# A change to a kernel

A Trainium2 kernel in raw Bass. Each change is traced through the code before it is run; then its result is given, and at the end why.

## The inputs

From the reference program:

~~~python
D_MODEL = 1024
BATCH = 1
SEQ = 512
DEPTH = 1
ROPE_THETA = 10000.0
NORM_EPS = 1e-6
Q_BLOCK = 128
DIFF_HEADS = 4
DIFF_HEAD_DIM = 64
DIFF_V_DIM = 2 * DIFF_HEAD_DIM
DIFF_WIDTH = DIFF_HEADS * DIFF_V_DIM
DIFF_QK_COLS = DIFF_HEADS * 2 * DIFF_HEAD_DIM
MLA_HEADS = 4
MLA_NOPE = 128
MLA_ROPE = 64
MLA_V = 128
MLA_Q_RANK = 384
MLA_KV_RANK = 256
MLA_WIDTH = MLA_HEADS * MLA_V
SPLIT_SIZES = (DIFF_QK_COLS, DIFF_QK_COLS, DIFF_WIDTH, DIFF_WIDTH,
               MLA_Q_RANK, MLA_KV_RANK, MLA_ROPE, MLA_WIDTH,
               D_MODEL, D_MODEL)
IN_COLS = sum(SPLIT_SIZES)
GRID_W = 64
CTX_LEN = 256
N_MIXERS = 2
N_HY_LAYERS = (DEPTH + N_MIXERS - 1) // N_MIXERS
N_ML_LAYERS = DEPTH // N_MIXERS
EPS = 1e-6
SHORT_W = 3
HY_EMB_BANDS = 16
HY_EMB_DIM = 1 + 2 * HY_EMB_BANDS
HY_FILTER_WIDTH = 64
HY_MAX_DECAY = math.log(1e-2) / 0.3
HY_MIN_DECAY = math.log(1e-2) / 1.5
ML_INNER = 2 * D_MODEL
ML_HEADS = 4
ML_HEAD_DIM = ML_INNER // ML_HEADS
ML_QKV_BLOCK = 4
def setup_inputs(seed=0):
    out = dict(first_inputs(seed))
    for name, value in second_inputs(seed + 1).items():
        if name != "x":
            out[name + "_2"] = value
    return out
def setup_inputs(seed=0):
    import zlib
    import numpy as np
    out = dict(_drawn_inputs(seed))
    spreads = {}
    factors = {'diff_lambda_q1': 8.0,
     'diff_lambda_k1': 5.835,
     'diff_lambda_q2': 200.0,
     'diff_lambda_k2': 2.683,
     'diff_subln': 4.235,
     'mla_q_norm': 8.0,
     'mla_kv_norm': 8.0,
     'mod_b_2': 3.383,
     'norm_g_2': 8.0,
     'final_g_2': 19.799,
     'hy_b_in_2': 8.0,
     'hy_sc_b_2': 8.0,
     'hy_f_b1_2': 8.0,
     'hy_f_b2_2': 7.698,
     'hy_f_b3_2': 7.082,
     'hy_freq_2': 8.0,
     'hy_b_out_2': 200.0,
     'ffn_conv_b_2': 59.027}
    for name, (base, spread) in spreads.items():
        noise = np.random.default_rng([zlib.crc32(name.encode()), seed]).standard_normal(out[name].shape)
        drawn = base * np.exp(spread * noise) if base else spread * noise
        out[name] = jnp.asarray(drawn.astype(out[name].dtype))
    for name, factor in factors.items():
        out[name] = (out[name] * factor).astype(out[name].dtype)
    return out
~~~

## The kernel

This version passes the check below. Parts that the changes do not touch are left out, as marked.

~~~python
from contextlib import ExitStack
import math
import numpy as np
import concourse.bass as bass
from concourse import mybir
F32 = mybir.dt.float32
BF16 = mybir.dt.bfloat16
F32R = mybir.dt.float32r
I32 = mybir.dt.int32
ALU = mybir.AluOpType
ACT = mybir.ActivationFunctionType
AX = mybir.AxisListType
P = 128
SEQ, D = 512, 1024
TT = SEQ // P
KD = D // P
NORM_EPS = 1e-6
HEADS = 4
HALF = 32
UNITS = 2 * HEADS
# ... lines 21 to 27 left out
ROWS, COLS = SEQ // 64, 64
# ... lines 29 to 33 left out
NF = SEQ // RES
# ... lines 35 to 39 left out
SLOT = 4096
LINE = 128
# ... lines 42 to 54 stand in the diff
PI_3 = float(np.float32(TWO_PI - PI_1 - PI_2))
ROUNDER = 1.5 * 2.0 ** 23
# ... lines 57 to 59 left out
for _name, _n in (("ident", P), ("norm_in", KD), ("norm_g1", KD), ("norm_g2", KD), ("q_norm", KQ), ("kv_norm", KKV),
                  ("hy_b_in", 24), ("hy_sc_w", 72), ("hy_sc_b", 24), ("conv_w", 9 * KF), ("conv_b", KF),
                  ("mod_b", MOD_TILES), ("minus_t", TT), ("f_b", 3), ("freq", 1), ("subln", 1)):
# ... lines 63 to 67 left out
for _name, _n in (("pos_emb", SEQ), ("f_w1", FW), ("f_w2", FW), ("f_w3", 2 * FW)):
# ... lines 69 to 77 left out
(C_DQ, C_DK, C_DV, C_LAT0, C_LAT1, C_DGATE, C_UQ, C_UKV, C_MGATE, C_GD0, C_GD1, C_GM0, C_GM1,
# ... lines 79 to 85 left out
BY_TOKENS = (C_DQ, C_DK, C_DV, C_LAT0, C_LAT1, C_DGATE, C_MGATE, C_WO0, C_WO1, C_HYO, C_HYO + 1)
LAT_W = (Q_RANK + KV_RANK + 2 * HALF) // 2
PIECE = SLOT // 4
NET_AFTER = (2, 4, 7)
PIECES = 4
# ... lines 91 to 97 stand in the diff
        if name not in sems:
            sems[name] = ctx.enter_context(nc.semaphore(name))
        return sems[name]
    with ctx:
# ... lines 102 to 114 left out
        def part(ap):
            pitch, n = ap.ap[0]
            first, column = divmod(ap.offset, pitch)
            a, b, twin = next(x for x in twins[ap.tensor.name] if x[0] <= column < x[1])
            return bass.AP(twin, first * (b - a) + column - a, [[b - a, n]] + [list(x) for x in ap.ap[1:]])
        x_sb = sb_twice("x_sb", [P, TT, D])
        hT = sb_twice("hT", [P, KD, SEQ])
        ring = sb_twice("ring", [P, RING, SLOT])
        mod_g = sb("mod_g", [P, 2, D])
        row = sb_twice("row", [P, D])
# ... lines 125 to 127 left out
        stat = sb("stat", [P, 96])
# ... lines 129 to 131 left out
        modc = sb("modc", [P, MOD_TILES])
        arena = sb_twice("arena", [P, 111 * 256], [(256 * a, 256 * b) for a, b in ((0, 44), (54, 70), (70, 111))])
        bank = [ctx.enter_context(nc.psum_tensor(f"bank{i}", [P, 512], F32))[:, :] for i in range(8)]
        def at(kb, n, tiles=None):
            ap = arena[:, int(kb * 256):int(kb * 256) + n]
            return ap if tiles is None else ap.rearrange("p (a b) -> p a b", a=tiles)
# ... lines 138 to 152 left out
        cqT = at(91, KQ * SEQ, KQ)
        ckv_low = at(89, 4096, KKV)[:, :, 0:SEQ]
        ckvT = at(71, KKV * SEQ, KKV)
        roped = [at(75, 2048, TT), at(83, 2048, TT)]
        kr2 = at(83, TT * P, TT)
        qr = at(85, 1024, TT)
# ... lines 159 to 165 stand in the diff
        probs1 = [at(54, 1280), at(59, 1280)]
        probs2 = at(64, 1280)
# ... lines 168 to 170 left out
        sgd = at(91, KD * SEQ, KD)
        sgm = at(32, KD * SEQ, KD)
        junk = at(54, D)
        x_norm = at(16, TT * D, TT)
        norm_row = at(48, D)
        fout = at(0, 2 * D)
        wout = [at(8, D), at(24, D)]
        wout_high = [at(12, D), at(28, D)]
        abs_sum = [at(70, 512), at(52, 512)]
        deltas = at(58, D)
        bias_row = at(107, D)[0:1, :]
        norm_half = [at(79, 512)[0:1, :], row[0:1, SEQ:D]]
# ... lines 183 to 187 left out
        h3T = row[:, 0:SEQ]
        rope_tmp = row[:, SEQ:D]
        fwd_tab = at(75, 1024, 8)
        inv_tab = at(79, 1024, 8)
# ... lines 192 to 197 left out
        x0c = at(0, KD * SEQ, KD)
# ... lines 199 to 222 left out
        MHALF, ONE, NLAM, RNORM, SUBLN = 64, 68, 69, 78, 86
        def st(c, n=1, parts=P):
            return stat[0:parts, c:c + n]
        def chunk(c):
            return ring[:, slot_of(c), :]
        def chunk_landed(eng, c, more=0):
            i = sum(slot_of(b) == slot_of(c) for b in range(C_DK, c + 1))
            eng.wait_ge(sem(f"chunk_landed{slot_of(c)}"), 16 * i + more)
# ... lines 231 to 240 left out
        FIRST_GATE = len(pieces)
        pieces += [(C_GD0, j, "fill_done", j + 5) for j in range(4)]
        pieces += [((C_GD1, C_GM0, C_GM1)[j // 4], j % 4, "gate_done", j + 1) for j in range(12)]
        FIRST_PD = len(pieces)
# ... lines 245 to 313 left out
        cq_low = chunk(C_UQ)[:, KQ * UQ_W:KQ * UQ_W + KQ * SEQ].rearrange("p (k t) -> p k t", k=KQ)
# ... lines 315 to 322 left out
        def _(sp):
            for m in range(TT):
                sp.dma_start(x_sb[:, m, :], x_d[m * P:(m + 1) * P, :]).then_inc(sem(f"x_in{m}"), 16)
            def load_chunk(c):
                before = [b for b in range(c) if slot_of(b) == slot_of(c)]
                if before:
                    name, count = chunk_used[before[-1]]
                    sp.wait_ge(sem(name), count)
                n = {C_UQ: KQ * UQ_W, C_UKV: KKV * UKV_W}.get(c, SLOT)
# ... lines 332 to 338 stand in the diff
            for c in range(C_DK, C_HYO + 2):
                if c != C_FOUT:
                    load_chunk(c)
                if c == C_WO0:
                    sp.wait_ge(sem("merge_done"), KD)
                    sp.dma_start(fout, stream_d[C_FOUT][:, 0:2 * D]).then_inc(sem("fout_in"), 16)
            for m in range(TT):
                sp.dma_start(x_sb[:, m, :], spill_d[m * P:(m + 1) * P, :]).then_inc(sem(f"x_in{m}"), 16)
            load_chunk(C_UP)
            load_chunk(C_UP + 1)
            with nc.sync.Fori(0, 7, 2) as past:
                for t in range(2):
                    c = C_UP + 2 + t
                    sp.wait_ge(sem("up_done"), 4 * past + 4 * (t + 1))
                    sp.dma_start(chunk(c), stream_d[past + c]).then_inc(sem(f"chunk_landed{slot_of(c)}"), 16)
            for c in range(C_UP + 10, N_CHUNKS):
                load_chunk(c)
            for m in range(TT):
                sp.wait_ge(sem("y_ready"), m + 1)
                sp.dma_start(out_d[m * P:(m + 1) * P, 512:D], out_tok[m][:, 512:D]).then_inc(sem("y_stored"), 16)
            sp.wait_ge(sem("y_stored"), 32 * TT)
        @block.tensor
        def _(pe):
            held = {}
            def take(b, name, count):
                if b in held and held[b] != (name, count):
                    pe.wait_ge(sem(held[b][0]), held[b][1])
                held[b] = (name, count)
# ... lines 367 to 580 left out
            def fill(u, qs=range(PIECES), last=True):
# ... lines 582 to 600 left out
                else:
                    pe.wait_ge(sem("piece_low"), FIRST_GATE + u - 4 + 1)
# ... lines 603 to 606 left out
            def values(u, between=None):
# ... lines 608 to 614 left out
                def weigh(i):
# ... lines 616 to 619 left out
                    product(bank[7][:, i * P:(i + 1) * P],
                            [(pT[i % 2][:, j * P:(j + 1) * P], v[:, j, h * P:(h + 1) * P])
                             for j in range(i + 1)]).then_inc(sem("pv_done"), 1)
# ... lines 623 to 634 left out
            def turn_output(u):
                pe.wait_ge(sem("o_ready"), u + 1)
# ... lines 637 to 689 left out
            for i in range(2 * KD):
                o = ((qT, kT), (qn, dv))[i // KD]
                d = i % KD
                if d == 0:
                    pe.wait_ge(sem("oT_low"), (HEADS, UNITS)[i // KD])
                if i % 2 == 0:
                    pe.wait_ge(sem("piece_low"), FIRST_PD + i // 2 + 1)
# ... lines 697 to 701 left out
            def abs_norm(n):
# ... lines 703 to 705 left out
                nc.tensor.matmul(bank[b][0:1, :], st(ONE), abs_sum[n], start=True, stop=True).then_inc(sem("norm_done"), 1)
# ... lines 707 to 777 left out
            def taps_spectrum(c):
# ... lines 779 to 784 left out
                take(1, "spec_copied", 2 * i + 1)
                transform(1, [table(2)], even, odd)
                take(0, "spec_read", i + 1)
                transform(0, [table(0)], even, odd)
                take(2, "spec_copied", 2 * i + 2)
                transform(2, [table(1), table(3)], even, odd)
                take(3, "spec_read", i + 1)
                transform(3, [table(1), minus_3], odd, even)
            def z_spectrum(c):
                pe.wait_ge(sem("zT_out"), 2 * c + 2)
                z = lambda res: zT[:, res, c * CH:(c + 1) * CH]
                for b, res in ((1, 2), (0, 0), (3, 3), (2, 1)):
                    take(b, "spec_read", Z_SPEC[c] + 1)
                    transform(b, [table(res)], z, z)
            def turn_normed(tag, src, k, banks):
# ... lines 800 to 804 left out
                take(b, f"{tag}_high", k + 1)
                turn(b, [src[:, m, k * P:(k + 1) * P] for m in range(TT)]).then_inc(sem(f"{tag}_turned"), 1)
            pe.wait_ge(sem("tables_in"), 32)
            taps_spectrum(0)
            def second_spectrum():
                pe.wait_ge(sem("n2_full"), KD)
                taps_spectrum(1)
# ... lines 812 to 826 stand in the diff
            first_tiles(FIRST_HYZ, x_low, 4, "hyz_done", "n2", lambda i: ("hyz_conv", i + 1),
# ... lines 828 to 832 left out
            def turn_z(c):
                pe.wait_ge(sem("z_ready"), c + 1)
                take(7, "zT_out", c + 1)
                z = z_buf[c % 2].rearrange("p (m r) -> p r m", r=RES)
                turn(7, [z[:, res, :] for res in range(RES)]).then_inc(sem("z_turned"), 1)
            def inverse(i):
                c, cs = i // 2, slice(i % 2 * P, (i % 2 + 1) * P)
                if i == 0:
                    pe.wait_ge(sem("tables_in"), 48)
                pe.wait_ge(sem("spec_read"), Z_SPEC[c] + 1)
                b = inverse_bank(i)
                take(b, "y_out", i + 1)
                for res in range(RES):
                    ins = product(bank[b][:, res * NF:(res + 1) * NF],
                                  [(uv_block(c, P_BLOCK[res])[:, cs], inv_tab[:, res, :]),
                                   (uv_block(c, Q_BLOCK[res])[:, cs], inv_tab[:, RES + res, :])])
# ... lines 849 to 855 stand in the diff
            for c in (1, 2):
# ... lines 857 to 914 left out
            first = PIECES + 8
# ... lines 916 to 931 left out
        def _(act):
            def wait(name, count):
                act.wait_ge(sem(name), count)
            def copy(out, in_):
                return nc.scalar.activation(out, in_, ACT.Copy)
            def split_high(p, past=0):
                if p < PIECES:
                    wait(f"first_landed{p}", 16)
                else:
                    chunk_landed(act, pieces[p][0], 4 * past)
                if p >= PIECES:
                    name, count = piece_done(p - PIECES)
                    wait(name, 2 * past + count)
                low, high = piece_parts(p)
                copy(part(high), low).then_inc(sem("piece_high"), 1)
            squares = [0]
            def square(x, c, name, i, scratch=junk):
# ... lines 949 to 951 left out
                assert squares[0] == squares_at(name, i)
                nc.scalar.activation(scratch[:, 0:x.shape[1]], x, ACT.Square, accum_out=st(c)).then_inc(sem("squares_done"), 1)
# ... lines 954 to 957 left out
            split_high(0)
            split_high(1)
            for k in range(KD):
                wait("n1_turned", k + 1)
# ... lines 962 to 969 stand in the diff
            def net_out(i):
# ... lines 971 to 984 left out
            def qk_out(i):
                wait("qk_turned", i + 1)
                if i < 4:
                    ins = nc.scalar.activation(qT[:, i, :], bank[i], ACT.Identity, scale=-DIFF_SCALE)
# ... lines 989 to 1016 stand in the diff
            for m in range(TT):
                square(lat[:, m, 0:Q_RANK], SS_L + m, "lat", 2 * m, cqT[:, 0, :])
# ... lines 1019 to 1028 stand in the diff
            dgate_out(0)
            dgate_out(1)
            for i in range(KQ + KKV):
# ... lines 1032 to 1037 left out
                    ins = nc.scalar.activation(part(cqT[:, i, :]), b, ACT.Identity, scale=sm("q_norm", i))
                else:
# ... lines 1040 to 1053 stand in the diff
                if h == 1:
                    for b in range(2):
# ... lines 1056 to 1062 left out
            def exps(u, maps=(0, 1)):
                latent = u >= HEADS
                base = 32 * (u % 2)
                for a in maps[0:1] if latent else maps:
# ... lines 1067 to 1071 left out
                    for i in range(TT):
# ... lines 1073 to 1075 left out
                        nc.scalar.activation(p, bank[b][:, c:c + n], ACT.Exp, bias=sums[:, base + 4 * a + i:base + 4 * a + i + 1],
                                             scale=-1.0,
                                             accum_out=sums[:, base + 8 + 4 * a + i:base + 9 + 4 * a + i]).then_inc(sem("exp_out"), 1)
            def output_squares(u):
# ... lines 1080 to 1083 left out
                for m in range(TT):
                    ins = nc.scalar.activation(o_sq[:, m, :], o[:, m, :], ACT.Square, accum_out=st(c + m))
# ... lines 1086 to 1089 left out
            def probs_out(u):
                for i in range(TT):
                    n = 4 * u + i
                    wait("p_turned", n + 1)
                    if n >= 2:
                        wait("pv_done", n - 1)
                    copy(pT[i % 2][:, 0:(i + 1) * P], bank[5 + i % 2][:, 0:(i + 1) * P]).then_inc(sem("pT_out"), 1)
            def output_out(u):
# ... lines 1098 to 1104 left out
                nc.scalar.activation(kT[:, u, :], bank[6], ACT.Identity, scale=st(SUBLN))
                nc.scalar.activation(part(qT[:, u, :]), bank[6], ACT.Identity, scale=st(SUBLN)).then_inc(sem("oT_out"), 1)
            for m in range(2):
                split_high(FIRST_MGATE + m)
            mv_out(0)
            exps(0, (0,))
            split_high(FIRST_MGATE + 2)
# ... lines 1112 to 1114 left out
            split_high(FIRST_MGATE + 3)
            mv_out(3)
            fill_out(0)
            for u in range(UNITS):
# ... lines 1119 to 1124 stand in the diff
                        output_squares(u)
                for p in GATE_PIECES[u]:
                    split_high(FIRST_GATE + p)
                if u >= 2:
                    output_out(u - 2)
                if u + 1 < UNITS:
                    fill_out(u + 1)
            act.dma_start(early, early_d).then_inc(sem("early_in"), 16)
            split_high(FIRST_GATE + 6)
            split_high(FIRST_GATE + 7)
            for i in range(12):
                if i - 2 in NET_AFTER:
                    net_out(NET_AFTER.index(i - 2))
                split_high(FIRST_GATE + 8 + i)
                wait("gate_done", i + 1)
                dst = sgd[:, 4 + i, :] if i < 4 else sgm[:, i - 4, :]
                nc.scalar.activation(dst, bank[i % 4], ACT.Sigmoid).then_inc(sem("gate_out"), 1)
                if i in (1, 2):
# ... lines 1143 to 1151 stand in the diff
            wait("gate_done", 12)
# ... lines 1153 to 1167 stand in the diff
            for d in range(KD):
                if d < KD - 1:
                    wait("merge_out", KD + d + 1)
                if d == KD - 1:
                    split_high(FIRST_WO + PIECES - 1)
                    wait("merge_out", KD + d + 1)
                copy(part(hT[:, d, :]), sgd[:, d, :]).then_inc(sem("sgd_high"), 1)
                if d in (1, 3, 5):
                    split_high(FIRST_WO + d // 2)
# ... lines 1177 to 1196 left out
            def square_x2(m):
                wait("x2_ready", m + 1)
                act.dma_start(spill_d[m * P:(m + 1) * P, :], x_sb[:, m, :]).then_inc(sem(f"x_in{m}"), 16)
# ... lines 1200 to 1206 left out
            split_high(FIRST_WO + PIECES)
            abs_out(1)
            decay_out(3)
            for p in range(FIRST_WO + PIECES + 1, FIRST_HYZ):
                split_high(p)
# ... lines 1212 to 1220 left out
            split_high(FIRST_HYZ)
            square_x1(TT - 1)
# ... lines 1223 to 1228 stand in the diff
                wait("spec_done", 4 * n + 1)
# ... lines 1230 to 1237 left out
            def high_out(tag, s, banks, ks=range(KD)):
                for k in ks:
                    wait(f"{tag}_turned", k + 1)
                    nc.scalar.activation(part(hT[:, k, :]), bank[banks[k % len(banks)]], ACT.Identity,
                                         scale=modc[:, (2 * s + 1) * KD + k:(2 * s + 1) * KD + k + 1],
                                         bias=modc[:, 2 * s * KD + k:2 * s * KD + k + 1]).then_inc(sem(f"{tag}_high"), 1)
            spec_first(0)
            split_high(FIRST_HYZ + 2)
            spec_second(0)
            split_high(FIRST_HYZ + 3)
# ... lines 1248 to 1257 left out
            def hyz_out(i):
# ... lines 1259 to 1262 left out
                split_high(FIRST_HYZ + PIECES + i)
            def hyx_out(i):
                wait("hyx_done", i + 1)
                hy_out(x0c[:, i, :], hyx_bank(i), i, "hyx_out")
                split_high(FIRST_HYX + PIECES + i)
# ... lines 1268 to 1282 left out
            hyz_out(3)
# ... lines 1284 to 1295 stand in the diff
                z_out(2 * c)
# ... lines 1297 to 1314 left out
            for p in range(FIRST_HYO + PIECES, FIRST_UP):
                split_high(p)
# ... lines 1317 to 1319 left out
            for p in range(FIRST_UP, FIRST_UP + 2):
                split_high(p)
            for m in range(TT):
                wait("hyo_out", TT + m + 1)
                square(x_sb[:, m, 512:D], SS + m, "x3", m)
            act.dma_start(row[:], rows_d[2:3, :].partition_broadcast(P).rearrange("p a d -> p (a d)")).then_inc(sem("row_in"), 16)
            split_high(FIRST_UP + 2)
            split_high(FIRST_UP + 3)
# ... lines 1328 to 1341 left out
            def silu(j, past=0):
                wait("conv_done", past + j)
                c = conv[(j - 1) % 2]
                nc.scalar.activation(c, c, ACT.Silu).then_inc(sem("silu_out"), 1)
# ... lines 1346 to 1355 left out
            for p in range(FIRST_DOWN + 4, len(pieces)):
                split_high(p)
            def store_left(m):
                wait("x_rs", 2 * TT + m + 1)
                nc.scalar.activation(out_tok[m][:, 0:512], out_tok[m][:, 0:512], ACT.Copy, scale=st(RS_L + m)).then_inc(sem("y_left"), 1)
                wait("y_left", m + 1)
                act.dma_start(out_d[m * P:(m + 1) * P, 0:512], out_tok[m][:, 0:512]).then_inc(sem("y_stored"), 16)
# ... lines 1363 to 1365 left out
            for m in range(TT):
                wait("down_out", TT + m + 1)
                square(x_sb[:, m, 512:D], SS_L + m, "x4", m, x4_squares)
# ... lines 1369 to 1372 left out
        def _(pool):
            steps = [0]
            def wait(name, count):
                pool.wait_ge(sem(name), count)
            def link(ins):
                steps[0] += 1
                ins.then_inc(sem("pool_step"), 1)
                pool.wait_ge(sem("pool_step"), steps[0])
            def rsqrt(dst, src, n, width, name):
                link(nc.gpsimd.tensor_scalar(st(dst, n), st(src, n), 1.0 / width, NORM_EPS, ALU.mult, ALU.add))
                nc.gpsimd.tensor_tensor(st(dst, n), st(dst, n), st(MHALF, n), ALU.pow).then_inc(sem(name), 1)
            def mean_left(left, name):
                wait("squares_done", squares_at(name, TT - 1))
                link(nc.gpsimd.tensor_scalar(st(left, TT), st(left, TT), 1.0 / D, NORM_EPS, ALU.mult, ALU.add))
            def rsqrt_sum(dst, src, left, name):
                link(nc.gpsimd.tensor_scalar(st(dst), st(src), 1.0 / D, st(left), ALU.mult, ALU.add))
                nc.gpsimd.tensor_tensor(st(dst), st(dst), st(MHALF), ALU.pow).then_inc(sem(name), 1)
            link(nc.gpsimd.memset(st(MHALF, 4), -0.5))
            nc.gpsimd.memset(st(ONE), 1.0).then_inc(sem("one_ready"), 1)
# ... lines 1392 to 1399 stand in the diff
                rsqrt(RS_L + 4, SS_L + 4, 4, KV_RANK, "roots")
            def head_roots(h):
                wait("o_ss", h + 1)
                rsqrt(RS_H + 4 * (h % 2), SS_H + 4 * (h % 2), 4, P, "roots")
            def subtract(low, high):
                return nc.gpsimd.tensor_tensor(part(low), low, part(high), ALU.subtract)
# ... lines 1406 to 1427 stand in the diff
            def z_product(c):
# ... lines 1429 to 1439 left out
            def sum_wout(n):
                for d, op in ((0, ALU.add), (1, ALU.subtract)):
                    nc.gpsimd.tensor_tensor(wout[n][:, 512 * d:512 * d + 512], fout[:, 512 * n:512 * n + 512],
                                            fout[:, D + 512 * n:D + 512 * n + 512], op).then_inc(sem("wout_sum"), 1)
# ... lines 1444 to 1456 left out
            def root_x1(m):
                wait("squares_done", squares_at("x1", m))
                rsqrt(RS + m, SS + m, 1, D, "x_rs")
# ... lines 1460 to 1516 left out
        def _(dve):
            steps = [0]
            V = nc.vector
            def wait(name, count):
                dve.wait_ge(sem(name), count)
            def link(ins):
                steps[0] += 1
                ins.then_inc(sem("dve_step"), 1)
                dve.wait_ge(sem("dve_step"), steps[0])
# ... lines 1526 to 1539 left out
            for m in range(TT):
                wait("roots", m + 1)
                V.tensor_scalar(x1_norm[:, m, :], x_sb[:, m, :], st(RS + m), None, ALU.mult).then_inc(sem("n1_scaled"), 1)
# ... lines 1543 to 1635 left out
            V.tensor_scalar(st(SUBLN), sm("subln", 0), 1.0 - LAMBDA_INIT, None, ALU.mult).then_inc(sem("subln_ready"), 1)
# ... lines 1637 to 1653 left out
            def combine(u):
# ... lines 1655 to 1657 left out
                if u >= HEADS:
                    for i in range(TT):
                        V.reciprocal(r1[:, i:i + 1], sums[:, base + 8 + i:base + 9 + i]).then_inc(sem("probs_ready"), 1)
                    return
                weighted = sums[:, base + 16:base + 20]
                V.reciprocal(r1, sums[:, base + 8:base + 12])
                link(V.tensor_scalar(weighted, sums[:, base + 8:base + 12], st(NLAM), None, ALU.mult))
                wait("exp_out", exps_before(u + 1))
                link(V.reciprocal(ratio, sums[:, base + 12:base + 16]))
                link(V.tensor_tensor(ratio, ratio, weighted, ALU.mult))
# ... lines 1668 to 1671 left out
            def output(u):
                base = 32 * (u % 2)
                o = o_tok[u % 2]
                wait("pv_done", 4 * u + 4)
# ... lines 1676 to 1679 left out
            def gate_output(u):
                h, o = u % HEADS, o_tok[u % 2]
                wait("o_read", u + 1)
                if u < HEADS:
                    wait("roots", TT + 2 + u + 1)
                    r = st(RS_H + 4 * (u % 2), 4).unsqueeze(2).broadcast_to([P, TT, P])
                    link(V.tensor_tensor(o, o, r, ALU.mult))
# ... lines 1687 to 1691 left out
                V.tensor_tensor(o, o, g[:, :, h * P:(h + 1) * P], ALU.mult).then_inc(sem("o_ready"), 1)
            def split_output(u):
                high, low = ((qn, dv) if u >= HEADS else (qT, kT))
# ... lines 1695 to 1702 stand in the diff
                    c = modc[:, (2 * s + 1) * KD:(2 * s + 2) * KD]
                    ins = V.scalar_tensor_tensor(out=c, in0=c, scalar=1.0, in1=small[:, SMALL[name]], op0=ALU.add, op1=ALU.mult)
                ins.then_inc(sem("modc_ready"), 1)
            wait("lambda_exps", 1)
            link(V.tensor_scalar(st(NLAM), sums[:, 61:62], sums[:, 60:61], LAMBDA_INIT, ALU.subtract, ALU.subtract))
# ... lines 1708 to 1712 left out
            for u in range(UNITS - 1):
# ... lines 1714 to 1716 left out
                for p in GATE_PIECES[u]:
                    split_low(FIRST_GATE + p)
# ... lines 1719 to 1722 left out
            gate_output(UNITS - 2)
            split_output(UNITS - 4)
# ... lines 1725 to 1733 stand in the diff
                    net_layer(NET_AFTER.index(p - FIRST_GATE - 7))
# ... lines 1735 to 1738 left out
            for d in range(KD):
                wait("merge_done", d + 1)
                V.tensor_tensor(sgd[:, d, :], sgd[:, d, :], bank[d], ALU.mult).then_inc(sem("merge_out"), 1)
                if d % 2:
                    split_low(FIRST_PD + 4 + d // 2)
            for d in range(KD):
                wait("merge_done", KD + d + 1)
                wait("merge_out", KD + d)
                link(V.tensor_tensor(bank[d], sgm[:, d, :], bank[d], ALU.mult))
                V.tensor_tensor(sgd[:, d, :], sgd[:, d, :], bank[d], ALU.add).then_inc(sem("merge_out"), 1)
                if d in (3, 5):
# ... lines 1750 to 1755 stand in the diff
                wait("abs_ready", 2 * i + 2)
                ins = V.tensor_tensor(both if t else a, both, abs_tap(i, 1), ALU.max)
                if t:
                    link(ins)
# ... lines 1760 to 1762 left out
            def bias_tap(n):
                s = slice(n * 512, n * 512 + 512)
                wait("norm_done", n + 1)
                V.tensor_copy(norm_half[n], bank[NORM_BANK[n]][0:1, :]).then_inc(sem("norm_read"), 1)
                wait("norm_read", n + 1)
                link(V.tensor_tensor(bias_row[:, s], bias_row[:, s], norm_half[n], ALU.mult))
# ... lines 1769 to 1772 left out
            link(V.tensor_tensor(hy_mid[:], small[:, SMALL["hy_b_in"]],
# ... lines 1774 to 1799 left out
            def scale_n2(m):
                wait("x2_rs", m + 1)
                wait("x2_ready", m + 1)
                V.tensor_scalar(x_norm[:, m, :], x_sb[:, m, :], st(RS2 + m), None, ALU.mult).then_inc(sem("n2_scaled"), 1)
# ... lines 1804 to 1836 left out
            def input_full(tag, s, banks, x, ks=range(KD)):
                for k in ks:
                    wait(f"{tag}_high", k + 1)
                    V.tensor_scalar(x[:, k, :], bank[banks[k % len(banks)]], modc[:, (2 * s + 1) * KD + k:(2 * s + 1) * KD + k + 1],
                                    modc[:, 2 * s * KD + k:2 * s * KD + k + 1], ALU.mult, ALU.add).then_inc(sem(f"{tag}_full"), 1)
# ... lines 1842 to 1881 left out
            def pointwise(c, beside):
# ... lines 1883 to 1904 left out
                first = step(by_first(ma, x, k_ab[:, 0:2, cs]))
# ... lines 1906 to 1918 left out
                first = step(by_first(ma, u, k_cd[:, 0:2, cs]))
# ... lines 1920 to 1950 left out
            def short_conv(out, b, tile):
# ... lines 1952 to 1954 left out
                return V.scalar_tensor_tensor(out=out[:, 0:SEQ - 1], in0=bank[b][:, 1:SEQ], scalar=w(2), in1=out[:, 0:SEQ - 1],
# ... lines 1956 to 1962 left out
            def inverse_out(i):
# ... lines 1964 to 1967 left out
                V.scalar_tensor_tensor(out=x, in0=y, scalar=st(RNORM + i), in1=x, op0=ALU.mult,
# ... lines 1969 to 1986 left out
            hyz_conv(2)
# ... lines 1988 to 1997 stand in the diff
                hyz_conv(4 * c + 4)
                hyz_conv(4 * c + 5)
# ... lines 2000 to 2005 stand in the diff
                    inverse_out(1)
# ... lines 2007 to 2013 left out
            wait("row_in", 16)
            wait("modg_in", 16)
            link(V.tensor_tensor(row[:], row[:], mod_g[:, 0, :], ALU.mult))
            for m in range(TT):
                wait(f"x_in{m}", 64)
                link(V.tensor_tensor(x_sb[:, m, :], x_sb[:, m, :], row[:], ALU.add))
            for i in range(2 * TT + 1):
                if i < 2 * TT:
# ... lines 2022 to 2025 left out
                    link(V.tensor_tensor(t, bank[(i + 4) % 8], mod_g[:, 0, s], ALU.mult))
                    V.tensor_tensor(x_sb[:, m, s], x_sb[:, m, s], t, ALU.add).then_inc(sem("hyo_out"), 1)
                if i > TT:
# ... lines 2029 to 2031 left out
                    V.tensor_scalar(x_norm[:, m, :], x_sb[:, m, :], st(RS + m), None, ALU.mult).then_inc(sem("n3_scaled"), 1)
# ... lines 2033 to 2064 left out
            for i in range(2 * TT + 1):
                if i < 2 * TT:
# ... lines 2067 to 2073 left out
                    wait("row_in", 32)
                    link(V.tensor_tensor(out_tok[m][:, s], x_sb[:, m, s], row[:, s], ALU.mult))
                if i > TT:
                    m = i - TT - 1
                    wait("x_rs", 2 * TT + m + 1)
                    V.tensor_scalar(out_tok[m][:, 512:D], out_tok[m][:, 512:D], st(RS_L + m), None, ALU.mult).then_inc(sem("y_ready"), 1)
# ... lines 2080 to 2101 left out
def kernel(**inputs):
# ... lines 2103 to 2155 left out
    for name, v, n in (("norm_in", a["norm_in"][0], KD), ("norm_g1", a["norm_g_2"][0, 0], KD),
# ... lines 2157 to 2160 left out
                       ("mod_b", a["mod_b_2"][0, by_use], MOD_TILES)):
# ... lines 2162 to 2182 left out
    arrays = {
        "x_in": a["x"][0], "pos_in": np.ascontiguousarray(a["positions"][0].reshape(TT, P).T.astype(np.int32)),
        "weights_in": stream, "mod_w_in": mod, "cond_in": a["c_2"], "small_in": small, "early_in": early,
        "rowed_in": rowed, "masks_in": masks.reshape(P, 2 * P).astype(ml_dtypes.bfloat16),
        "tables_in": _transform_tables(), "deltas_in": deltas, "rows_in": rows,
    }
    arrays = {k: np.ascontiguousarray(v) for k, v in arrays.items()}
    nc = _bacc.Bacc("TRN2", target_bir_lowering=False, num_devices=1)
    args = [nc.dram_tensor(k, v.shape, mybir.dt.from_np(v.dtype), kind="ExternalInput").ap() for k, v in arrays.items()]
# ... lines 2192 to 2197 stand in the diff
~~~

## The check

Each version is built for the chip and then run in the instruction-level simulator with its race detector on. The run must end, and the outputs must be finite and agree with the reference within bounds. A version can fail by a data race, a semaphore race, a deadlock, NaN or inf, wrong values, a read of memory that it has not written, or a refusal by the build. The simulator fills memory that was never written with NaN and refuses most reads of bytes that still belong to an earlier tile. The race detector takes semaphore waits and drains, with what follows from them, as order. Queue order serves between TensorE's matmuls and transposes, except in the row-tile case below; on another engine it does not order a compute instruction's write after an earlier compute instruction's read, whatever the distance. It also counts as data races, when nothing orders them, two engines on one PSUM bank and 32-partition quadrant, reads included; two matmuls from different row tiles of one tiling mode into one bank and quadrant; and two Pool instructions in which different Q7 cores both read or both write the same 16 partitions, the cores being counted from each operand's start partition. A wait on an engine's compute instruction covers its earlier compute instructions. Most reads of SBUF or PSUM bytes last written under another tensor's name are refused, padding included.

## Change 1, to the kernel above

~~~diff
--- before.py
+++ after.py
@@ -42,13 +42,13 @@
 RING = 3
 MASKED = 1e30
 MOD_TILES = 6 * KD
-MOD_BUFFERS = 4
-LATENT_ROOTS_AFTER = 34
+MOD_DVE = 18
+MOD_POOL = MOD_TILES - MOD_DVE
+DVE_LOAD_AFTER = (2, 3, 5, 7, 8, 10, 12, 13, 15, 17, 19, 20, 22, 24, 25, 27)
+MOD_SUMS_AFTER_GATE = (0, 0, 2, 1, 2, 2, 1, 2, 2, 1, 2, 1)
+MOD_SUMS_AFTER_PIECE = (3, 3, 4, 4)
 GATE_PIECES = ((), (), (0,), (1,), (2,), (3,), (4, 5), ())
 UQ_W, UKV_W = 768, 1024
-MOD_BY_PIECE = {4: (0, 0), 5: (0, 0), 6: (0, 3), 7: (3, 7), 8: (7, 8), 9: (8, 10), 10: (10, 12), 11: (12, 15), 12: (15, 16),
-                13: (16, 18), 14: (18, 18), 15: (21, 23), 16: (23, 23), 17: (23, 25), 18: (25, 26), 19: (26, 26),
-                20: (30, 30), 21: (30, 30), 22: (30, 32), 23: (32, 32)}
 TWO_PI = 2.0 * math.pi
 PI_1 = 6.28125
 PI_2 = float(np.float32(np.round((TWO_PI - PI_1) * 2 ** 20) / 2 ** 20))
@@ -91,7 +91,7 @@
 def slot_of(c):
     return RING - 1 if c == C_FOUT else (c if c < C_FOUT else c - 1) % (RING - 1)
 def build_program(nc, x_d, pos_d, stream_d, mod_d, cond_d, small_d, early_d, rowed_d, masks_d,
-                  tables_d, deltas_d, rows_d, spill_d, mod_row_d, out_d):
+                  tables_d, deltas_d, rows_d, spill_d, norm_row_d, mod_row_d, out_d):
     ctx = ExitStack()
     sems = {}
     def sem(name):
@@ -159,7 +159,8 @@
         dgate = at(75, 2048, TT)
         mgate = at(83, 2048, TT)
         cond_row = mod_g[:, 0, :]
-        modw = [at(99, D), at(103, D), at(65, D), mod_g[:, 1, :]]
+        modw_pool = [mod_g[:, 1, :], at(65, D), at(69, D)]
+        modw_dve = [at(75, D), at(79, D)]
         x1_norm = at(75, TT * D, TT)
         rowed = at(107, N_ROWED)
         cos_t, sin_t, nsin_t = (at(109 + 0.5 * i, 128) for i in range(3))
@@ -332,7 +333,6 @@
                 sp.dma_start(chunk(c)[:, 0:n], stream_d[c][:, 0:n]).then_inc(sem(f"chunk_landed{slot_of(c)}"), 16)
             for p in range(PIECES):
                 sp.dma_start(piece_parts(p)[0], stream_d[C_DQ][:, p * PIECE:(p + 1) * PIECE]).then_inc(sem(f"first_landed{p}"), 16)
-            sp.dma_start(cond_row, cond_d.partition_broadcast(P).rearrange("p a d -> p (a d)")).then_inc(sem("cond_in"), 16)
             sp.dma_start(rowed, rowed_d).then_inc(sem("constants_in"), 16)
             sp.dma_start(pos_sb[:], pos_d).then_inc(sem("constants_in"), 16)
             sp.dma_start(masks[:], masks_d.rearrange("p (a b) -> p a b", a=2)).then_inc(sem("constants_in"), 16)
@@ -812,15 +812,6 @@
                 abs_norm(1)
             def turn_n2(k):
                 turn_normed("n2", x_norm, k, N2_BANKS)
-            def norms_by_channel():
-                pe.wait_ge(sem("norm_read"), 2)
-                take(2, "rnorm_read", 1)
-                for n in range(2):
-                    for c in range(4):
-                        j = 4 * n + c
-                        ins = nc.tensor.matmul(bank[2][:, j:j + 1], norm_half[n][:, c * P:(c + 1) * P],
-                                               stat[0:1, ONE:ONE + 1], start=True, stop=True)
-                    ins.then_inc(sem("rnorm_done"), 1)
             def late_taps(i):
                 if i % 2:
                     taps_spectrum(2 + i // 2)
@@ -849,7 +840,6 @@
                 ins.then_inc(sem("y_done"), 1)
             turn_z(0)
             hyz(4)
-            norms_by_channel()
             turn_z(1)
             hyz(5)
             z_spectrum(0)
@@ -962,8 +952,6 @@
                 nc.scalar.activation(part(hT[:, k, :]), bank[k % 4], ACT.Identity, scale=sm("norm_in", k)).then_inc(sem("n1_high"), 1)
                 if k in (1, 3):
                     split_high(2 + k // 2)
-            wait("cond_in", 16)
-            nc.scalar.activation(cond_row, cond_row, ACT.Silu).then_inc(sem("cond_ready"), 1)
             for i, t in enumerate((sin_t, cos_t)):
                 wait("angle_ready", i + 1)
                 nc.scalar.activation(t, t, ACT.Sin).then_inc(sem("rope_table"), 1)
@@ -989,28 +977,25 @@
                 else:
                     ins = copy(kT[:, i - 4, :], bank[i - 4])
                 ins.then_inc(sem("qk_out"), 1)
-            def mod_sums(first, end):
-                for j in range(first, end):
+            mod_sums_done = [0]
+            def mod_sums(n):
+                for j in range(mod_sums_done[0], mod_sums_done[0] + n):
                     wait("mod_scaled", j + 1)
-                    w = modw[j % MOD_BUFFERS]
+                    w = modw_pool[j % len(modw_pool)]
                     nc.scalar.activation(w, w, ACT.Copy, accum_out=modc[:, j:j + 1]).then_inc(sem("mod_summed"), 1)
+                mod_sums_done[0] += n
             for p in range(4, 15):
                 split_high(p)
-                mod_sums(*MOD_BY_PIECE[p])
             for i in range(8, 12):
                 input_out(i)
-            mod_sums(18, 21)
             for i in range(4):
                 qk_out(i)
             for p in range(15, 20):
                 split_high(p)
-                mod_sums(*MOD_BY_PIECE[p])
             for i in range(12, 16):
                 input_out(i)
-            mod_sums(26, 30)
             for p in range(20, 24):
                 split_high(p)
-                mod_sums(*MOD_BY_PIECE[p])
             for i in range(16, 20):
                 input_out(i)
             wait("in_out", 12)
@@ -1019,10 +1004,8 @@
                 square(lat[:, m, Q_RANK:Q_RANK + KV_RANK], SS_L + 4 + m, "lat", 2 * m + 1, cqT[:, 0, :])
             for i in range(4, 8):
                 qk_out(i)
-            mod_sums(32, 36)
             for k in range(KQ):
                 split_high(FIRST_UQ + k)
-                mod_sums(36 + k, 37 + k)
             def dgate_out(m):
                 wait("dgate_done", tile_done(4, m))
                 nc.scalar.activation(dgate[:, m, :], bank[4 + m], ACT.Silu).then_inc(sem("dgate_out"), 1)
@@ -1040,14 +1023,11 @@
                     ins = nc.scalar.activation(part(ckvT[:, i - KQ, :]), b, ACT.Identity, scale=sm("kv_norm", i - KQ))
                 ins.then_inc(sem("lat_out"), 1)
             dgate_out(3)
-            mod_sums(39, 43)
             split_high(FIRST_UKV)
             for h in range(HEADS):
                 wait("latq_done", TT + h + 1)
                 nc.scalar.activation(qn[:, h, :], bank[4 + h], ACT.Identity, scale=-MLA_SCALE).then_inc(sem("qn_out"), 1)
-                mod_sums(43 + h, 44 + h)
             split_high(FIRST_UKV + 1)
-            mod_sums(47, 48)
             for h in range(HEADS):
                 wait("latk_done", h + 1)
                 copy(kn[:, h, :], bank[4 + h]).then_inc(sem("latk_out"), 1)
@@ -1119,6 +1099,8 @@
                 probs_out(u)
                 if u == HEADS:
                     nc.scalar.activation(mgate, mgate, ACT.Silu).then_inc(sem("mgate_ready"), 1)
+                    wait("cond_in", 16)
+                    nc.scalar.activation(cond_row, cond_row, ACT.Silu).then_inc(sem("cond_ready"), 1)
                 if u + 1 < UNITS:
                     exps(u + 1)
                     if u < HEADS:
@@ -1143,9 +1125,7 @@
                     output_out(UNITS - 3 + i)
                 if i == 2:
                     nc.scalar.activation(sgd[:, 0:4, :], sgd[:, 0:4, :], ACT.Sigmoid).then_inc(sem("sgd_ready"), 1)
-            wait("gates_ready", 1)
-            act.dma_start(mod_row_d.rearrange("a (t p) -> p (a t)", p=P), modc[:, 4 * KD:MOD_TILES],
-                          allow_slow_non_contiguous=True).then_inc(sem("mod_row_out"), 16)
+                mod_sums(MOD_SUMS_AFTER_GATE[i])
             act.dma_start(norm_row, rows_d[0:1, :].partition_broadcast(P).rearrange("p a d -> p (a d)")).then_inc(sem("norm_row_in"), 16)
             wait("o_ready", UNITS)
             act.dma_start(bias_row, rows_d[3:4, :]).then_inc(sem("filter_rows_in"), 16)
@@ -1153,15 +1133,16 @@
             for m in range(TT):
                 act.dma_start(x_sb[:, m, :], x_d[m * P:(m + 1) * P, :]).then_inc(sem(f"x_in{m}"), 16)
             split_high(FIRST_PD + 4)
+            mod_sums(MOD_SUMS_AFTER_PIECE[0])
             act.dma_start(minus[:], tables_d[:, 2048:2304]).then_inc(sem("tables_in"), 16)
-            act.dma_start(at(75, 1024), tables_d[:, 0:1024]).then_inc(sem("tables_in"), 16)
-            wait("mod_row_out", 16)
-            act.dma_start(mod_g[:].rearrange("p a b -> p (a b)"),
-                          mod_row_d.partition_broadcast(P).rearrange("p a d -> p (a d)")).then_inc(sem("modg_in"), 16)
+            for p in range(FIRST_PD + 5, FIRST_PD + 8):
+                split_high(p)
+                mod_sums(MOD_SUMS_AFTER_PIECE[p - FIRST_PD - 4])
+            assert mod_sums_done[0] == MOD_POOL
             wait("h3_ready", 1)
             act.dma_start(deltas, deltas_d.partition_broadcast(P).rearrange("p a d -> p (a d)")).then_inc(sem("filter_rows_in"), 16)
-            for p in range(FIRST_PD + 5, FIRST_PD + 8):
-                split_high(p)
+            wait("mod_dve_done", MOD_DVE)
+            act.dma_start(at(75, 1024), tables_d[:, 0:1024]).then_inc(sem("tables_in"), 16)
             def wout_split(n):
                 wait("wout_sum", 2 * n + 2)
                 copy(part(wout_high[n]), wout[n]).then_inc(sem("wout_high"), 1)
@@ -1223,6 +1204,9 @@
             square_x2(TT - 2)
             split_high(FIRST_HYZ + 1)
             square_x2(TT - 1)
+            wait("gates_ready", 1)
+            act.dma_start(mod_row_d.rearrange("a (t p) -> p (a t)", p=P), modc[:, 4 * KD:MOD_TILES],
+                          allow_slow_non_contiguous=True).then_inc(sem("mod_row_out"), 16)
             def spec_first(n):
                 if n:
                     wait("spec_read", n)
@@ -1284,12 +1268,20 @@
             spec_copy(K_SPEC[3])
             z_out(0)
             hyz_out(4)
-            wait("rnorm_done", 2)
-            act.dma_start(inv_tab, tables_d[:, 1024:2048].rearrange("p (a b) -> p a b", a=8)).then_inc(sem("tables_in"), 16)
-            act.dma_start(row[:], rows_d[1:2, :].partition_broadcast(P).rearrange("p a d -> p (a d)")).then_inc(sem("row_in"), 16)
+            wait("norm_read", 2)
+            for n in range(2):
+                act.dma_start(norm_row_d[:, n * 512:n * 512 + 512], norm_half[n]).then_inc(sem("norm_row_out"), 16)
             z_out(1)
             hyz_out(5)
             spec_copy(Z_SPEC[0])
+            wait("norm_row_out", 32)
+            act.dma_start(st(RNORM, KD), norm_row_d.rearrange("a (k p) -> p (a k)", p=P),
+                          allow_slow_non_contiguous=True).then_inc(sem("norm_cols_in"), 16)
+            wait("mod_row_out", 16)
+            act.dma_start(mod_g[:].rearrange("p a b -> p (a b)"),
+                          mod_row_d.partition_broadcast(P).rearrange("p a d -> p (a d)")).then_inc(sem("modg_in"), 16)
+            act.dma_start(inv_tab, tables_d[:, 1024:2048].rearrange("p (a b) -> p a b", a=8)).then_inc(sem("tables_in"), 16)
+            act.dma_start(row[:], rows_d[1:2, :].partition_broadcast(P).rearrange("p a d -> p (a d)")).then_inc(sem("row_in"), 16)
             for c in (1, 2):
                 hyz_out(4 * c + 2)
                 hyz_out(4 * c + 3)
@@ -1392,8 +1384,15 @@
             for m in range(TT):
                 wait("squares_done", squares_at("n1", m))
                 rsqrt(RS + m, SS + m, 1, D, "roots")
-            def load_mod(j):
-                pool.dma_start(modw[j % MOD_BUFFERS], mod_d[:, j * D:(j + 1) * D]).then_inc(sem(f"modw_in{j % MOD_BUFFERS}"), 16)
+            def load_pool(j):
+                b = j % len(modw_pool)
+                pool.dma_start(modw_pool[b], mod_d[:, j * D:(j + 1) * D]).then_inc(sem(f"modw_in{b}"), 16)
+            def load_dve(j):
+                if j >= len(modw_dve):
+                    wait("mod_dve_done", j - len(modw_dve) + 1)
+                a = (MOD_POOL + j) * D
+                b = j % len(modw_dve)
+                pool.dma_start(modw_dve[b], mod_d[:, a:a + D]).then_inc(sem(f"modw_dve_in{b}"), 16)
             def latent_roots():
                 wait("squares_done", squares_at("lat", 7))
                 rsqrt(RS_L, SS_L, 4, Q_RANK, "roots")
@@ -1406,22 +1405,27 @@
             def split_low(p, past=0):
                 wait("piece_high", past + (p + 1))
                 subtract(*piece_parts(p)).then_inc(sem("piece_low"), 1)
-            chunk_landed(pool, C_DK)
-            for j in range(MOD_BUFFERS - 1):
-                load_mod(j)
+            latent_roots()
+            pool.dma_start(cond_row, cond_d.partition_broadcast(P).rearrange("p a d -> p (a d)")).then_inc(sem("cond_in"), 16)
+            for h in range(HEADS):
+                head_roots(h)
             wait("cond_ready", 1)
-            for j in range(MOD_TILES):
-                w = modw[j % MOD_BUFFERS]
-                wait(f"modw_in{j % MOD_BUFFERS}", 16 * (j // MOD_BUFFERS + 1))
-                nc.gpsimd.tensor_tensor(w, w, cond_row, ALU.mult).then_inc(sem("mod_scaled"), 1)
-                if j + MOD_BUFFERS - 1 < MOD_TILES:
+            load_pool(0)
+            wait("o_ready", HEADS)
+            load_dve(0)
+            load_dve(1)
+            wait("pv_done", 4 * UNITS)
+            load_pool(1)
+            for j in range(MOD_POOL):
+                b = j % len(modw_pool)
+                wait(f"modw_in{b}", 16 * (j // len(modw_pool) + 1))
+                nc.gpsimd.tensor_tensor(modw_pool[b], modw_pool[b], cond_row, ALU.mult).then_inc(sem("mod_scaled"), 1)
+                if j + 2 < MOD_POOL:
                     if j:
                         wait("mod_summed", j)
-                    load_mod(j + MOD_BUFFERS - 1)
-                if j == LATENT_ROOTS_AFTER:
-                    latent_roots()
-            for h in range(HEADS):
-                head_roots(h)
+                    load_pool(j + 2)
+                if j in DVE_LOAD_AFTER:
+                    load_dve(len(modw_dve) + DVE_LOAD_AFTER.index(j))
             def hid_low_out(j):
                 wait("hid_high", j + 1)
                 subtract(hid[:, j, :], hid_high(j)).then_inc(sem("hid_low"), 1)
@@ -1695,8 +1699,15 @@
                 high, low = high[:, u % HEADS, :], low[:, u % HEADS, :]
                 wait("oT_out", u + 1)
                 V.tensor_tensor(part(low), low, part(high), ALU.subtract).then_inc(sem("oT_low"), 1)
+            def mod_tile(j):
+                b = j % len(modw_dve)
+                wait(f"modw_dve_in{b}", 16 * (j // len(modw_dve) + 1))
+                c = MOD_POOL + j
+                V.scalar_tensor_tensor(out=modw_dve[b], in0=modw_dve[b], scalar=1.0, in1=cond_row, op0=ALU.mult, op1=ALU.mult,
+                                       accum_out=modc[:, c:c + 1]).then_inc(sem("mod_dve_done"), 1)
             def modulation():
-                wait("mod_summed", MOD_TILES)
+                wait("mod_summed", MOD_POOL)
+                wait("mod_dve_done", MOD_DVE)
                 V.tensor_tensor(modc[:], modc[:], small[:, SMALL["mod_b"]], ALU.add).then_inc(sem("gates_ready"), 1)
                 wait("gates_ready", 1)
                 for s, name in enumerate(("norm_g1", "norm_g2")):
@@ -1725,9 +1736,10 @@
             output(UNITS - 1)
             gate_output(UNITS - 1)
             split_output(UNITS - 3)
-            modulation()
+            wait("cond_ready", 1)
             for p in range(FIRST_GATE + 6, FIRST_PD + 4):
                 split_low(p)
+                mod_tile(p - FIRST_GATE - 6)
                 if p in (FIRST_GATE + 8, FIRST_GATE + 9):
                     split_output(p - FIRST_GATE + UNITS - 10)
                 if p - FIRST_GATE - 7 in NET_AFTER:
@@ -1750,6 +1762,7 @@
                     split_low(FIRST_WO + (d - 3) // 2)
             split_low(FIRST_WO + 2)
             split_low(FIRST_WO + 3)
+            modulation()
             def add_abs(i):
                 n, t = i // 4, i % 4
                 a, both = abs_sum[n], abs_tap(i, 0)
@@ -1988,10 +2001,6 @@
             hyz_conv(3)
             taps_groups(3)
             hyz_conv(4)
-            wait("rnorm_done", 2)
-            V.reciprocal(st(RNORM, KD), bank[2][:, 0:KD]).then_inc(sem("rnorm_read"), 1)
-            wait("rnorm_read", 1)
-            link(V.tensor_scalar(st(RNORM, KD), st(RNORM, KD), 2.0 / (2 * SEQ), None, ALU.mult))
             hyz_conv(5)
             pointwise(0, lambda j: hyz_conv(6 + j))
             for c in (1, 2):
@@ -2000,6 +2009,9 @@
                 pointwise(c, lambda j: hyz_conv(4 * c + 6 + j))
             hyx_conv(0)
             hyx_conv(1)
+            wait("norm_cols_in", 16)
+            link(V.reciprocal(st(RNORM, KD), st(RNORM, KD)))
+            link(V.tensor_scalar(st(RNORM, KD), st(RNORM, KD), 2.0 / (2 * SEQ), None, ALU.mult))
             inverse_out(0)
             def last_beside(j):
                 if j:
@@ -2192,6 +2204,7 @@
     out = nc.dram_tensor("y_out", (SEQ, D), F32, kind="ExternalOutput").ap()
     spill = nc.dram_tensor("x_spill", (SEQ, D), F32, kind="Internal").ap()
     mod_row = nc.dram_tensor("mod_row", (1, 2 * D), F32, kind="Internal").ap()
-    build_program(nc, *args, spill, mod_row, out)
+    norm_row = nc.dram_tensor("norm_row", (1, D), F32, kind="Internal").ap()
+    build_program(nc, *args, spill, norm_row, mod_row, out)
     r = _run(nc, [arrays], core_ids=[0])
     return r.results[0]["y_out"].reshape(1, SEQ, D)
~~~

### Trace

1. The hunks, in order.
 - Constants: `MOD_DVE = 18`, `MOD_POOL = 30`, `DVE_LOAD_AFTER` (16 entries), two schedules of sums for ACT.
 - `build_program` gains `norm_row_d`.
 - Buffers: `modw_pool` (mod_g[:,1], 65..69 KiB, 69..73 KiB) and `modw_dve` (75..79, 79..83 KiB).
 - SP: the `cond_row` load goes to Pool.
 - PE: `norms_by_channel` (bank 2, `rnorm_done`) goes.
 - ACT: the cond Silu moves to u == HEADS; `mod_sums` moves into the gate loop and the PD pieces; the loads of tables, `mod_g`, `inv_tab` and `row` move; the norm row goes through DRAM into `RNORM`.
 - Pool: `load_pool`, `load_dve`, the roots first, then 30 multiplies.
 - DVE: `mod_tile`, one call in the `split_low` loop; `modulation()` moves past the WO splits; the reciprocal of RNORM reads the DMA's columns.
 - The DRAM tensor `norm_row`.

2. Sums on ACT. The gate schedule 0,0,2,1,2,2,1,2,2,1,2,1 adds to 16, and the piece schedule 3+3+4+4 adds to 14. The total 30 matches `assert mod_sums_done[0] == MOD_POOL`. The first nonzero entry, at i = 2, waits for `mod_scaled` 2. Pool multiplies tile 1 after its load, which needs `pv_done` 32, and no part of that depends on i = 2. This closes.

3. Start of the Pool stream. Could the moved `head_roots` starve something? `latent_roots` waits only on the lat squares. `head_roots(h)` needs `o_ss`, made by ACT's `output_squares` for u < HEADS. `cond_ready` comes at u == HEADS on ACT, after `wait("cond_in", 16)`; Pool issues that DMA before the head roots. `load_dve(0)` waits for `o_ready` 4, after which the differential gate in dgate (75..83 KiB) has been read by the four `gate_output` calls with u < HEADS. No cycle appears here.

4. Pool ring. At j = 0 there is no wait and `load_pool(2)` fills buffer 2 (69..73 KiB), untouched by this stream before. At j = 1 the wait is `mod_summed` 1 and `load_pool(3)` fills buffer 0, whose tile 0 is then summed. At j = 27 the wait is 27 and `load_pool(29)` fills buffer 2, last holding tile 26. The counts `16 * (j // 3 + 1)` agree with ten loads per buffer. The ring closes, given that Pool reaches each j.

5. DVE loads. `load_dve(0)` and `load_dve(1)` come first, then `load_dve(2 + index)` after j in `DVE_LOAD_AFTER`, so loads 2..17, 18 in all. `load_dve(j)` waits `mod_dve_done` ≥ j - 1: load 2 (after j = 2) waits 1; load 15 (after j = 24) waits 14; load 16 (after j = 25) waits 15; load 17 (after j = 27) waits 16. Each load thus needs the DVE to finish the tile two before it.

6. Does the DVE make 18 tiles? The only printed call is `mod_tile(p - FIRST_GATE - 6)` inside `for p in range(FIRST_GATE + 6, FIRST_PD + 4)`. The piece list is built in adjacent lines: `FIRST_GATE = len(pieces)`, then 4 entries for `C_GD0`, then `for j in range(12)`, then `FIRST_PD = len(pieces)`. So FIRST_PD = FIRST_GATE + 16. ACT confirms it: it splits FIRST_GATE + 8 + i for i up to 11, which is FIRST_GATE + 19, and next `FIRST_PD + 4` = FIRST_GATE + 20. The DVE loop therefore runs p from FIRST_GATE + 6 to FIRST_GATE + 19: 14 trips, `mod_tile(0)` to `mod_tile(13)`.

7. Could four more calls stand elsewhere? The next four pieces are split in the merge loop, `if d % 2: split_low(FIRST_PD + 4 + d // 2)`, which is printed whole and has no `mod_tile`. The name is introduced by this diff, so a call in an untouched left-out line would have had no definition before. `mod_dve_done` is incremented only in `mod_tile`. Its final value is 14, against `MOD_DVE` = 18.

8. The consequences. Pool reaches j = 25, multiplies tile 25 (`mod_scaled` 26), loads pool tile 27, then calls `load_dve(16)` and waits for `mod_dve_done` 15. The count stays at 14, so Pool stops for ever. ACT's cumulative sums after the pieces are 19, 22, 26, 30: after FIRST_PD + 7 it sums tiles 26..29 and waits for `mod_scaled` 27, which never comes. Had it passed that, `wait("mod_dve_done", MOD_DVE)` asks for 18. DVE, if its other waits are met, stops at `modulation()`'s `wait("mod_summed", MOD_POOL)`, with at most 26, or earlier at a `split_low` of a WO piece that ACT never made high. No schedule supplies the missing increments.

9. Could anything fail before that point? `cond_row` is read by Pool after `cond_ready`, and DVE has its own `wait("cond_ready", 1)` before the loop. `mod_tile` has two SBUF tensor inputs and an fp32 accumulator column, all starting at partition 0, so the different-quadrant hang described by the Trainium skill's VectorE page does not apply. DVE's write of `modw_dve[b]` precedes the reload through `mod_dve_done`. The buffer at 65..69 KiB overlaps probs2, whose readers are finished by `pv_done` 32. Buffer 2's 71..73 KiB overlaps ckvT, an input of the latent projections that precede those products.

10. The later places. `norm_row_out` 32 orders the two row stores before the column load, and `norm_cols_in` orders DVE's reciprocal after it. `mod_row_out` precedes the `mod_g` load. `row` is reloaded only after the norm halves have been stored, since ACT waits for 32 first. These lines sit behind the stall and are never reached.

11. Weighing. The missing four tiles are certain from printed arithmetic: 14 increments against waits of 15, 16 and 18. The earlier new accesses examined have waits in front of them. The forecast is a hang around the last PD pieces, with Pool at `load_dve(16)` and ACT and DVE held behind it.

Verdict before the run: it deadlocks (chance of passing: 3 in 100).

### Result

The version deadlocked.

~~~text
DeadlockException: Deadlock detected!
simulate(): machine quiescent with 14 timeline(s) still parked — deadlock:
  The program has branches, so an instruction said to be still to come may never run.
  Core 0: PL is stuck at I-6505 (DMACopy, kernel.py:1395): mod_dve_done (Sem221) is 14 and must be >= 15. Everything found on this core that adds to it has run; DVE I-7485 (TensorScalarPtr, kernel.py:1706) is the last in program order.
  Core 0: ACT is stuck at I-5587 (Activation, kernel.py:985): mod_scaled (Sem216) is 26 and must be >= 27. PL I-6507 (TensorTensor, kernel.py:1422) would add 1, but comes 1 instruction after I-6505, where PL is stuck; 3 more instructions would add to it.
  Core 0: PE is stuck at I-2320 (EventSemaphore, just before kernel.py:375): sgd_high (Sem168) is 0 and must be >= 1. ACT I-5599 (Activation, kernel.py:926) would add 1, but comes 6 instructions after I-5587, where ACT is stuck; 7 more instructions would add to it.
  Core 0: DVE is stuck at I-7535 (TensorTensor, kernel.py
~~~

## Trying a fix

Steps 6 to 8 found this: fourteen `mod_tile` calls leave `mod_dve_done` at 14, so Pool's `load_dve(16)` waits for 15 and ACT for `mod_scaled` 27. Tiles 14 to 17 are missing; the merge loop's four `split_low` calls continue the pairing. The DVE line is cut.

~~~diff
--- before.py
+++ after.py
@@ -1754,4 +1754,5 @@
                 if d % 2:
                     split_low(FIRST_PD + 4 + d // 2)
+                    mod_tile(14 + d // 2)
             for d in range(KD):
                 wait("merge_done", KD + d + 1)
~~~

At d = 1, 3, 5, 7 the DVE makes tiles 14 to 17, reaching 18. Loads 14 to 17 follow Pool tiles 22, 24, 25, 27, whose `mod_summed` counts need ACT's pieces `FIRST_PD + 5` to `FIRST_PD + 7`; those pieces likely rest on first-half merges, independent of these calls. Loads 16 and 17 need counts 15 and 16, supplied earlier. The remaining risk is a race or cycle in the later norm row, table and row loads, never reached before. Chance of passing: 77 in 100.

The patched version passed the check.

The patched version passed, which confirms that `mod_dve_done` reaches 18 and that no later line hid a second fault the check finds; it was not run on a chip. The patch cures the fault and supplies four modulation columns that nothing computed. It gives up no part of the change and adds only the waits of the four missing tiles. The forecast's first-half merges rest on left-out lines, as its word likely says.

## Why change 1 failed

A wait for more than the sum of all increments never ends; the rule comes from the code and the message. Before the change, one Pool loop over `range(MOD_TILES)` scaled every tile, so no split between engines could leave a remainder. A chip run would hang too (not run); the Trainium skill, "Debugging Trainium Hangs", names unsatisfiable semaphore waits as a cause.

The trace in hindsight. The forecast was right. Steps 5 and 6 decided it, by setting the loader's waits against the trips of the DVE loop; step 7 ruled out further calls by noting that the name is new.

Step 9 rests partly on left-out lines: who last reads `probs2` and `ckvT`. The patched version passed the check, which settles those doubts for the checker. Step 8 left open where the DVE stops, and the part of the message that is shown does not name its semaphore; its `split_low` alternative is the likely one.

To carry over. When work is divided between engines by a constant, count the calls that each loop really makes from its bounds, and compare the total of increments with every wait on that semaphore, including the waits in the loader that feeds it.
